# A change to a kernel

A Trainium2 kernel in raw Bass. Each change is traced through the code before it is run; then its result is given, and at the end why.

## The inputs

From the reference program:

~~~python
D_MODEL = 1024
BATCH = 1
SEQ = 512
DEPTH = 2
DEC_BATCH = 8
DEC_SEQ = 16
PAST_LEN = 256
CHUNK = 64
Q_BLOCK = 128
EPS = 1e-6
FOX_HEADS = 6
FOX_DIM = 64
FOX_W = FOX_HEADS * FOX_DIM
DSA_HEADS = 4
DSA_DIM = 64
DSA_W = DSA_HEADS * DSA_DIM
IDX_HEADS = 8
IDX_DIM = 32
TOPK_MAX = 256
MLA_HEADS = 6
MLA_Q_LORA = 256
MLA_KV_LORA = 128
MLA_NOPE = 64
MLA_ROPE = 32
MLA_V = 64
MLA_W = MLA_HEADS * MLA_V
ROPE_THETA = 10000.0
REL_BUCKETS = 32
REL_MAX_DIST = 128
D_FF = -(-8 * D_MODEL // (3 * 256)) * 256
IN_SPLITS = (FOX_W, FOX_W, FOX_W, FOX_HEADS,
             DSA_W, DSA_DIM, DSA_DIM, IDX_HEADS * IDX_DIM, IDX_DIM, IDX_HEADS,
             MLA_Q_LORA, MLA_KV_LORA, MLA_ROPE)
D_IN = sum(IN_SPLITS)
kernel_name = 'hybrid_streaming_encoder_step'
~~~

The reference program's inputs, by name, type and shape:

~~~text
x_prompt: float32 [1, 512, 1024]
x_sample: float32 [8, 16, 1024]
cache_fox_k: float32 [2, 8, 256, 6, 64]
cache_fox_v: float32 [2, 8, 256, 6, 64]
cache_fox_logf: float32 [2, 8, 256, 6]
cache_dsa_k: float32 [2, 8, 256, 64]
cache_dsa_v: float32 [2, 8, 256, 64]
cache_idx_k: float32 [2, 8, 256, 32]
cache_mla_ckv: float32 [2, 8, 256, 128]
cache_mla_kpe: float32 [2, 8, 256, 32]
rel_bias: float32 [32, 4]
norm_mix: float32 [2, 1024]
w_in: float32 [2, 1024, 2254]
fox_gq: float32 [2, 64]
fox_gk: float32 [2, 64]
fox_bf: float32 [2, 6]
dsa_gq: float32 [2, 64]
dsa_gk: float32 [2, 64]
idx_gk: float32 [2, 32]
mla_gqa: float32 [2, 256]
mla_wqb: float32 [2, 256, 576]
mla_gqn: float32 [2, 64]
mla_gqr: float32 [2, 32]
mla_gkv: float32 [2, 128]
mla_gkr: float32 [2, 32]
mla_wkvb: float32 [2, 128, 768]
mla_gkn: float32 [2, 64]
w_fox_out: float32 [2, 384, 1024]
w_dsa_out: float32 [2, 256, 1024]
w_mla_out: float32 [2, 384, 1024]
w_gate: float32 [2, 1024, 3072]
w_o: float32 [2, 1024, 1024]
norm_ffn: float32 [2, 1024]
w_ffn_in: float32 [2, 1024, 5632]
w_ffn_out: float32 [2, 2816, 1024]
~~~

## The kernel

This version passes the check below. Parts that the changes do not touch are left out, as marked.

~~~python
from contextlib import ExitStack
import concourse.bass as bass
from concourse import mybir
F32 = mybir.dt.float32
F32R = mybir.dt.float32r
BF16 = mybir.dt.bfloat16
ALU = mybir.AluOpType
ACT = mybir.ActivationFunctionType
AX = mybir.AxisListType
P = 128
D, DEPTH, SEQ, DECB, DECT, PAST = 1024, 2, 512, 8, 16, 256
FH, DH, MH, IH = 6, 4, 6, 8
HD, IDM, ROPE = 64, 32, 32
QL, KVL = 256, 128
DFF = 2816
TT = (SEQ + DECB * DECT) // P
PT_TILES = SEQ // P
NTOK = TT * P
HALF = NTOK // 2
KD = D // P
MD = HD + ROPE
# ... lines 22 to 24 left out
PAD = -K_SAMPLE % 8
# ... lines 26 to 89 left out
I_FOX, I_MLA, I_DSA = 0, len(FOX_ITEMS), len(FOX_ITEMS) + len(MLA_ITEMS)
ALL_ITEMS = FOX_ITEMS + MLA_ITEMS + DSA_ITEMS
N_ITEMS = len(ALL_ITEMS)
I_FOXS, I_MLAS, I_DSAS = I_MLA - DECB, I_DSA - DECB, N_ITEMS - DECB
# ... lines 94 to 96 left out
SIDE = [[] for _ in range(N_ITEMS + 6)]
# ... lines 98 to 105 left out
for _t in range(TT):
    SIDE[I_FOXS + 2 + _t].append(("mla_turn", _t))
    SIDE[I_FOXS + 1 + _t].append(("mla_norm", _t))
    SIDE[I_FOXS + _t].append(("mla_expand", _t))
    SIDE[I_FOXS - 1 + _t].append(("mla_latent", _t))
for _n in range(len(IX_JOBS)):
    SIDE[_n - _n % 2].append(("index", _n))
    SIDE[_n - _n % 2 + 1].append(("index_sum", _n))
for _n in range(len(PICKS)):
# ... lines 115 to 121 stand in the diff
_JOBS_OF = {"foxs_out": 1, "mlas_out": 1, "dsas_out": 1, "mla_streams": 1, "mla_turn": 4, "mla_absorb": 2, "mla_expand": 4, "mlas_keys": 2, "mla_latent": 1,
            "index": 1}
JOB, JOBS = {}, 0
DSA_ORDER = [TT - 1] + list(range(PT_TILES))
for _part, _jobs in ([(("dsa", _t), 2) for _t in DSA_ORDER] + [(("gate_sums", 0), 2), (("gate_past", 0), 1), (("weights", 0), 1)]
                     + [_part for _b in range(DECB) for _part in
                        [(("fox", _b - 2), 2)] * (0 <= _b - 2 < TT)]
                     + [(_p, 3 if _p == ("mla_expand", TT - 1) else _JOBS_OF[_p[0]]) for _side in SIDE for _p in _side if _p[0] in _JOBS_OF]):
    JOB[_part] = JOBS
# ... lines 131 to 136 left out
for _n, _item in enumerate(ALL_ITEMS):
    _sum += GATE_WEIGHT[_item[0]]
    while (len(GATE_AT) + 1 - GATE_FIRST) * _total <= (GATE_HALVES - GATE_FIRST) * _sum:
        GATE_AT.append(_n - _n % 2 if _n < I_FOXS else _n + 1 - _n % 2 if I_MLA <= _n < I_MLAS - 4
                       else _n + (_n == I_MLAS - 3))
assert len(GATE_AT) == GATE_HALVES
GATE_KEPT = 6
GATES_IN = [[_k for _k in range(GATE_HALVES) if GATE_AT[_k] == _n] for _n in range(N_ITEMS + 6)]
NORMED = [0]
for _item in ALL_ITEMS:
# ... lines 147 to 163 stand in the diff
}
ROOT, ROOT_WIDTHS = {}, []
for _part, _w in ([(("dsa", _t), 6) for _t in range(TT)] + [(("fox", _t), 12) for _t in range(TT)]
                  + [(("latent", _t), 3) for _t in range(TT)]
                  + [(_p, {"mla_expand": 18, "mlas_keys": 12}[_p[0]]) for _side in SIDE for _p in _side
# ... lines 169 to 173 left out
    def __init__(self, sem, per_layer=0, credit=0):
        self.sem, self.per_layer, self.credit = sem, per_layer, credit
    def at(self, layer, n):
        return layer * self.per_layer + (self.credit + n)
def build_program(nc, io):
    ctx = ExitStack()
    with ctx:
        def sig(name, per_layer=0, credit=0):
            return Signal(ctx.enter_context(nc.semaphore(name)), per_layer, credit)
# ... lines 183 to 187 left out
        def place(name, shape, off, dt=F32):
# ... lines 189 to 201 left out
        def home(name, shape, dt=F32, of=None, off=0):
            at = r_pool + HOME[of or name] + off
            width = 2 if dt == BF16 else 4
            for n in shape[1:]:
                width *= n
            assert at + width <= nc.sbuf_usable_end, name
            return place(name, shape, at, dt)
# ... lines 209 to 234 left out
        xn = home("xn", [P, 2, D])
# ... lines 236 to 240 left out
        relb = home("relb", [P, P])
# ... lines 242 to 256 left out
        p_qk = home("p_qk", [P, TT, 768])
        p_m = home("p_m", [P, TT, 416])
        p_v = home("p_v", [P, TT, 390])
        p_d = home("p_d", [P, TT, 384])
# ... lines 261 to 274 left out
        cumt = home("cumt", [102, SEQ])
# ... lines 276 to 279 left out
        qz = home("qz", [P, 2, FH // 2, 96])
# ... lines 281 to 285 left out
        gate_new = home("gate_new", [102, P], BF16)
        vc = [home(f"vc{k}", [P, 2, FH * HD], F32, "vc", 3072 * k) for k in range(2)]
        kpe = home("kpe", [P, TT, ROPE])
        ropet = home("ropet", [P, 2, MH, ROPE])
        ct = home("ct", [P, 2, 3, P])
        qa = home("qa", [P, 2, MH, MD])
        ka = home("ka", [P, 2, MH, MD])
        qa_new = home("qa_new", [P, MH * MD], F32, "qa", 2304)
        ka_new = home("ka_new", [P, MH * HD], F32, "ka", 2304)
        qt, kt = (home(n, [MD, FH, SEQ]) for n in ("qt", "kt"))
        mv = home("mv", [P, PT_TILES, MH, HD])
        av = home("av", [P, 2, P])
# ... lines 298 to 312 stand in the diff
        xt0 = home("xt0", [P, NTOK])
        xt13 = home("xt13", [P, 3, NTOK])
        relu = home("relu", [P, 2, 512])
        pen = home("pen", [P, 1152])
        sdec = home("sdec", [P, PAD + PAST + P])
        iktb = home("iktb", [P, 2, PAST])
        relus = home("relus", [P, 4, PAST + P])
        wz = home("wz", [P, DECB, P])
        zi = home("zi", [P, 2, P])
        expd = home("expd", [P, IH, DECT])
        bias = home("bias", [P, DH, 512])
# ... lines 324 to 338 left out
        ps = ctx.enter_context(nc.psum_tensor("ps", [P, 8, 512], F32))
# ... lines 340 to 366 left out
        it_scores, it_max, it_exp, it_sum, it_tr, it_pt, it_pv, it_out = (
            sig(n, N_ITEMS) for n in ("it_scores", "it_max", "it_exp", "it_sum", "it_tr", "it_pt", "it_pv", "it_out"))
        it_norm = sig("it_norm", NORMED[-1])
        tp_done, tp_out = sig("tp_done", JOBS), sig("tp_out", JOBS)
        dsa_ready, fox_ready, latent_ready = (sig(n, TT) for n in ("dsa_ready", "fox_ready", "latent_ready"))
        heads_ready, lat_ready, wkt_in = sig("heads_ready", TT), sig("lat_ready", DECB), sig("wkt_in", 16)
# ... lines 373 to 379 stand in the diff
        qz_ready, qzm_ready, zd_ready = (sig(n, DECB) for n in ("qz_ready", "qzm_ready", "zd_ready"))
        zi_ready, weights_ready, wz_ready = sig("zi_ready", 1), sig("weights_ready", 1), sig("wz_ready", 1)
        ix_done, ix_relu, ix_dec = (sig(n, DECB) for n in ("ix_done", "ix_relu", "ix_dec"))
# ... lines 383 to 385 left out
        dve_tick, pe_tick, pool_tick, sp_tick = (sig(n) for n in ("dve_tick", "pe_tick", "pool_tick", "sp_tick"))
        def rows_bcast(ap, n):
            return bass.AP(tensor=ap.tensor, offset=ap.offset, ap=[list(ap.ap[0]), [0, n]] + [list(x) for x in ap.ap[1:]])
# ... lines 389 to 399 left out
        def own_heads(at, b, src, pairs):
            cols = slice(SEQ + DECT * b, SEQ + DECT * b + DECT)
            return [(at[HD * e:HD * e + HD, 0:pairs, cols], stepped(src[HD * e:HD * e + HD, DECT * e:DECT * e + DECT], 2 * DECT, pairs))
                    for e in range(2)]
        SCALE = {"fox": HD ** -0.5, "mla": MD ** -0.5, "dsa": HD ** -0.5}
# ... lines 405 to 424 left out
        T_COPIED = 3
# ... lines 426 to 428 left out
        block = ctx.enter_context(nc.Block())
        def own_wait(eng, tick):
            eng.sem_inc(tick.sem, 1)
        @block.sync
        def _(sp):
            row = norm_row[:, :]
            strips = bass.AP(tensor=row.tensor, offset=row.offset, ap=[[32 * row.ap[0][0], 4], [1, D // 4]])
            sp.dma_start(strips, io["norms"][0].rearrange("(a n) -> a n", a=4)).then_inc(gnorm_in.sem, 16)
            sp.dma_start(onehot[:, :], io["onehot"]).then_inc(tab_in.sem, 16)
            sp.dma_start(relb[:, :], io["rel_bias"]).then_inc(tab_in.sem, 16)
# ... lines 439 to 441 left out
            for L in range(DEPTH):
# ... lines 443 to 456 left out
                def past(name, b):
# ... lines 458 to 460 left out
                for c in range(4 if L else 2, C_GATE):
                    chunk(c, c % 2, 2 * GROUPS[c // 4][1])
                    if c == 3 and L == 0:
                        load_gains(0)
                        sp.dma_start(masks_f32[:, :], io["masks"]).then_inc(masks_in.sem, 16)
                    if c == 8:
                        sp.wait_ge(w_used.sem, w_used.at(L, 2))
                        own_wait(sp, sp_tick)
                        sp.dma_start(lf_past[:, :, :, :], io["cache_fox_logf"][L]).then_inc(lf_in.sem, 16)
                    if c == 5:
                        sp.dma_start(wkv[:, :, :].rearrange("p h d -> p (h d)"), io["mla_wkvb"][L]).then_inc(wq_in.sem, 16)
                        sp.dma_start(wqb[:, :, :], io["mla_wqb"][L].rearrange("(k p) n -> p k n", p=P)).then_inc(wq_in.sem, 16)
                    if c == 4:
                        if L == 0:
                            sp.wait_ge(tab_early.sem, 1)
                            own_wait(sp, sp_tick)
                            sp.wait_ge(tab_late.sem, 1)
                            own_wait(sp, sp_tick)
                            sp.dma_start(io["bias_rows"].rearrange("h p n -> p h n"), bvec[:, :, :]).then_inc(tab_saved.sem, 16)
                            sp.wait_ge(masks_made.sem, 1)
                            own_wait(sp, sp_tick)
                        sp.wait_ge(y_out.sem, y_out.at(L, 0))
                        own_wait(sp, sp_tick)
                        sp.dma_start(iktb[:, :, :], io["cache_idx_kt"][L]).then_inc(iktb_in.sem, 16)
# ... lines 485 to 487 left out
                own_wait(sp, sp_tick)
                for t in range(TT):
                    sp.dma_start(out_rows("dsa_k", L, t), p_d[:, t, 256:320]).then_inc(store_dsa.sem, 16)
                    sp.dma_start(out_rows("dsa_v", L, t), p_d[:, t, 320:384]).then_inc(store_dsa.sem, 16)
                    sp.dma_start(out_rows("idx_k", L, t), p_i[:, t, 256:288]).then_inc(store_dsa.sem, 16)
                sp.wait_ge(fox_ready.sem, fox_ready.at(L, TT))
                own_wait(sp, sp_tick)
                sp.wait_ge(lf_log.sem, lf_log.at(L, 3))
                own_wait(sp, sp_tick)
# ... lines 497 to 501 left out
                def gate_store(k):
                    m, half = divmod(k, 2)
                    sp.wait_ge(g_moved.sem, g_moved.at(L, k + 1))
                    own_wait(sp, sp_tick)
                    sp.dma_start(io["gates"][m // 3, :, m % 3, half * HALF:(half + 1) * HALF], gst[:, half, :]).then_inc(g_out[half].sem, 16)
# ... lines 507 to 513 left out
                own_wait(sp, sp_tick)
                for t in range(TT):
                    sp.dma_start(out_rows("mla_ckv", L, t), p_m[:, t, QL:QL + KVL]).then_inc(store_mla.sem, 16)
                    sp.dma_start(out_rows("mla_kpe", L, t), kpe[:, t, :]).then_inc(store_mla.sem, 16)
                def fox_keys(b):
# ... lines 519 to 526 stand in the diff
                        at = lambda off, ap: bass.AP(tensor=rows.tensor, offset=h * P * NTOK + off, ap=ap)
                        sp.dma_start(bias[:, h, :], at(P - 1, [[NTOK - 1, P], [1, 512]])).then_inc(bias_in.sem, 16)
                        r = slice(h * DECT, (h + 1) * DECT)
                        sp.dma_start(biasd[r, 0:PAST], at(PAST - 1, [[NTOK - 1, DECT], [1, PAST]])).then_inc(bias_in.sem, 16)
                        sp.dma_start(biasd[r, PAST:PAST + P].rearrange("p (b t) -> p b t", t=DECT),
                                     at(SEQ - 1, [[NTOK - 1, DECT], [0, DECB], [1, DECT]])).then_inc(bias_in.sem, 16)
                def gates_back(n):
                    sp.dma_start(graw[n][:, :, :], io["gates"][n]).then_inc(g_in.sem, 16)
                for step in range(N_ITEMS + 2):
# ... lines 536 to 538 left out
                    if step == 6:
                        sp.wait_ge(store_dsa.sem, store_dsa.at(L, STORED * 3))
                        own_wait(sp, sp_tick)
                        sp.wait_ge(store_fox.sem, store_fox.at(L, STORED * 3))
                        own_wait(sp, sp_tick)
                        sp.wait_ge(store_mla.sem, store_mla.at(L, STORED * 2))
                        own_wait(sp, sp_tick)
                        sp.wait_ge(it_scores.sem, it_scores.at(L, 6))
                        own_wait(sp, sp_tick)
                        for b in range(4):
                            fox_keys(b)
                    if step == 12:
                        sp.wait_ge(it_max.sem, it_max.at(L, 12))
                        own_wait(sp, sp_tick)
                        for b in range(2):
                            sp.dma_start(vc[b][:, :, :], past("fox_v", b)).then_inc(vc_in[b].sem, 16)
                    b = step - (I_FOXS - 2)
                    if 4 <= b < DECB:
                        sp.wait_ge(it_scores.sem, it_scores.at(L, I_FOXS + b - 3))
                        own_wait(sp, sp_tick)
                        fox_keys(b)
                    b = step - (I_FOXS + 2)
                    if 2 <= b < DECB:
                        sp.wait_ge(it_pv.sem, it_pv.at(L, I_FOXS + b - 1))
                        own_wait(sp, sp_tick)
                        sp.dma_start(vc[b % 2][:, :, :], past("fox_v", b)).then_inc(vc_in[b % 2].sem, 16)
                    if step == 40:
                        sp.wait_ge(it_max.sem, it_max.at(L, 39))
# ... lines 567 to 573 stand in the diff
                    if 4 <= b < DECB:
# ... lines 575 to 587 stand in the diff
                        sp.wait_ge(it_max.sem, it_max.at(L, 70))
                        own_wait(sp, sp_tick)
                        sp.wait_ge(it_out.sem, it_out.at(L, 64))
                        own_wait(sp, sp_tick)
                        sp.dma_start(ktbd[0][:, :, :], io["cache_dsa_kt"][L, :, 0:4, :]).then_inc(ktbd_in[0].sem, 16)
                        sp.dma_start(dv_past[:, :, :, :], all_past("dsa_v")).then_inc(dv_in.sem, 16)
                    if step == 73:
                        sp.wait_ge(tp_out.sem, tp_out.at(L, JOB["mla_streams", 0] + 1))
                        own_wait(sp, sp_tick)
                        sp.dma_start(ktbd[1][:, :, :], io["cache_dsa_kt"][L, :, 4:8, :]).then_inc(ktbd_in[1].sem, 16)
                    if step == 73:
                        for half in range(2):
                            sp.wait_ge(g_out[half].sem, g_out[half].at(L, 16 * 3 * GATE_KEPT))
                            own_wait(sp, sp_tick)
                    if step in (73, 75, 77, 78, 79, 80):
                        sp.wait_ge(it_max.sem, it_max.at(L, step - 1))
                        own_wait(sp, sp_tick)
# ... lines 605 to 611 left out
                for n in range(KD - 2):
                    chunk(C_OUTS + 4 + n, n % 2)
                    if n == 1:
                        sp.wait_ge(y_used.sem, y_used.at(L, 9))
                        own_wait(sp, sp_tick)
                        if L:
                            sp.wait_ge(y_out.sem, y_out.at(L, 0))
                            own_wait(sp, sp_tick)
# ... lines 620 to 622 left out
                own_wait(sp, sp_tick)
                sp.dma_start(gnorm[:, :], io["norms"][2 * L + 1].partition_broadcast(P)).then_inc(gnorm_in.sem, 16)
                for c in range(C_O + 2, C_FF):
                    chunk(c, c % 2)
                def ff_chunk(c):
                    before = c - 4 if c >= C_FF + 6 else c - 2
                    if c < C_FF + 4 or c >= C_FF + 6:
                        sp.wait_ge(lo_made.sem, lo_made.at(L, MADE[before]))
                        own_wait(sp, sp_tick)
                    else:
                        sp.wait_ge(ln_tr.sem, ln_tr.at(L, 4 * TT))
                        own_wait(sp, sp_tick)
                    if before - before % 2 in FAST:
                        sp.wait_ge(sums_made.sem, sums_made.at(L, SUMS * (FAST.index(before - before % 2) + 1)))
                        own_wait(sp, sp_tick)
                    sp.dma_start(raw[raw_slot(c)][:, :], io["weights"][L, c]).then_inc(chunk_landed[raw_slot(c)].sem, 16)
# ... lines 639 to 641 left out
                own_wait(sp, sp_tick)
                sp.dma_start(gnorm[:, :], io["norms"][2 * L + 2].partition_broadcast(P)).then_inc(gnorm_in.sem, 16)
# ... lines 644 to 659 left out
        def _(pe):
# ... lines 661 to 677 left out
            def w_of(c):
                high, low = split_of(c)
                return (high, 0), (high, 1), (low, 0)
            for L in range(DEPTH):
# ... lines 682 to 768 left out
                def bank_of(j):
                    if j >= 2:
                        pe.wait_ge(tp_out.sem, tp_out.at(L, j - 1))
                    return 6 + j % 2
                def moved(j):
                    pe.wait_ge(tp_out.sem, tp_out.at(L, j))
                    own_wait(pe, pe_tick)
                def transposes(j, blocks):
# ... lines 777 to 783 stand in the diff
                    return bass.AP(tensor=a.tensor, offset=a.offset + n * P, ap=[list(a.ap[0]), [1, P]])
                def pair_scores(i):
                    kind, h, t, rows, blocks, width = item_shape(i)
                    if i >= 2:
# ... lines 788 to 793 left out
                    for e in range(2):
                        r = slice(HD * e, HD * e + HD)
                        mm = pe.matmul(ps[:, (i + e) % 3, 0:width], q[r, t * P:(t + 1) * P], k[r, 0:width], start=True, stop=not masked)
                        if not masked:
                            mm.then_inc(it_scores.sem, 1)
# ... lines 799 to 802 left out
                    if masked:
                        for e in range(2):
                            pe.matmul(ps[:, (i + e) % 3, t * P:width], msk("eye"), msk("causal" if kind == "fox" else "chunk"),
                                      start=False, stop=True).then_inc(it_scores.sem, 1)
                def scores(i):
# ... lines 808 to 812 left out
                    bank, past, new = i % 3, slice(0, PAST), slice(PAST, width)
# ... lines 814 to 822 left out
                    elif kind in ("foxs", "mlas"):
                        s = t % 2
                        if kind == "foxs":
                            if t == 0:
                                pe.wait_ge(gate_past_made.sem, gate_past_made.at(L, 1))
                            pe.wait_ge(ktb_in[t % 4].sem, ktb_in[t % 4].at(L, 16 * (t // 4 + 1)))
                            pe.wait_ge(qz_ready.sem, qz_ready.at(L, t + 1))
# ... lines 830 to 839 stand in the diff
                        for cols, keys in spans:
                            for pair in range(FH // 2):
                                r = slice(32 * pair, 32 * pair + 32)
                                pe.matmul(ps[r, bank, cols], q[:, s, pair, r], keys[:, pair, :], start=cols is past, stop=False)
# ... lines 844 to 861 left out
                    mm.then_inc(it_scores.sem, 1)
# ... lines 863 to 921 left out
                def beside(kind, n):
# ... lines 923 to 946 left out
                    if kind == "mla_turn":
                        pe.wait_ge(heads_ready.sem, heads_ready.at(L, n + 1))
                        if n < PT_TILES:
                            for m, src in enumerate((qa, ka)):
                                transposes(j + 2 * m, [src[:, s, h, :] for h in range(4)])
# ... lines 952 to 961 stand in the diff
                        transposes(j, [av[0:rows, s, :]])
                    if kind == "mla_streams":
                        moved(JOB["mlas_out", DECB - 1] + 1)
                        bank = bank_of(j)
                        for h in range(MH):
                            e, pair = h % 2, h // 2
# ... lines 968 to 970 left out
                    if kind == "mlas_keys":
                        pe.wait_ge(ctb_in[n % 4].sem, ctb_in[n % 4].at(L, 16 * (n // 4 + 1)))
# ... lines 973 to 1019 left out
                pe.matmul(ps[:, bank, 0:DECB], block(expd[:, :, :], 0), cst("bsel"), start=True, stop=True).then_inc(tp_done.sem, 1)
# ... lines 1021 to 1188 left out
        def _(act):
            def copy(dst, src, scale=1.0):
                return act.activation(dst, src, ACT.Copy, scale=scale)
# ... lines 1192 to 1194 left out
            for L in range(DEPTH):
# ... lines 1196 to 1262 left out
                def move(j, make):
                    act.wait_ge(tp_done.sem, tp_done.at(L, j + 1))
                    make(ps[:, 6 + j % 2, :]).then_inc(tp_out.sem, 1)
                def gate_move(k):
# ... lines 1267 to 1271 left out
                    if m >= 3 * GATE_KEPT:
                        dst = graw[m // 3][:, m % 3, half * HALF:(half + 1) * HALF]
                    else:
                        dst = gst[:, half, :]
                        if m:
                            act.wait_ge(g_out[half].sem, g_out[half].at(L, 16 * m))
                    copy(dst, ps[:, 5, 0:HALF]).then_inc(g_moved.sem, 1)
# ... lines 1279 to 1282 left out
                def as_blocks(b, n, rows=P):
                    return b[0:rows, 0:n * P].rearrange("p (k c) -> p k c", k=n)
                def exp(i):
# ... lines 1286 to 1290 left out
                    src = probs if kind[0:3] == "dsa" else ps
# ... lines 1292 to 1307 left out
                def outputs(i):
# ... lines 1309 to 1315 left out
                    else:
                        act.wait_ge(it_sum.sem, it_sum.at(L, i + 1))
                        over = mx[0:rows, i % 6, 3:4]
                        if kind == "dsas":
                            last = copy(av[0:rows, t % 2, :].rearrange("p (r d) -> p r d", r=2), rows_bcast(ps[0:rows, 4, 0:HD], 2), over)
                        else:
# ... lines 1322 to 1327 stand in the diff
                    if kind == "index":
                        w = (IX_JOBS[n][0] + 1) * P
                        if n < 2:
                            act.wait_ge(ix_dec.sem, ix_dec.at(L, DECB))
# ... lines 1332 to 1336 left out
                    if kind == "mla_expand":
# ... lines 1338 to 1349 left out
                        if n < PT_TILES:
                            move(j + 3, lambda b: copy(mv[:, n].rearrange("p h d -> p (h d)"), b[:, 0:384]))
                    if kind == "mla_turn" and n < PT_TILES:
                        move(j, heads_out(qt, 4, MD, n, 0, gcol[0:MD, 2:3]))
                        move(j + 1, heads_out(qt, 2, MD, n, 4, gcol[0:MD, 2:3]))
                        move(j + 2, heads_out(kt, 4, MD, n, 0))
# ... lines 1356 to 1366 stand in the diff
                        for m in range(2):
                            def k_parts(b):
                                copy(lat_scores[:, n % 3, m, :], b[:, 384:384 + MH * DECT])
                                return act.activation((sq_a, sq_b)[m][:, 0:384], b[:, 0:384], ACT.Square)
                            move(j + m, k_parts)
# ... lines 1372 to 1416 left out
                def index_relus(i):
# ... lines 1418 to 1420 left out
                    for j in range(4):
                        act.activation(relus[:, j, :], ps[:, j, 0:PAST + P], ACT.Relu).then_inc(ix_relu.sem, 1)
# ... lines 1423 to 1622 left out
        def _(dve):
# ... lines 1624 to 1632 left out
            for L in range(DEPTH):
                def step(ins):
                    dve.drain()
                    return ins
                def lo(c, slot, width=1024):
                    dve.wait_ge(hi_made.sem, hi_made.at(L, c + 1))
                    high, low = split_of(c)
                    dve.tensor_tensor(low[:, 0:width], raw[raw_slot(c)][:, 0:width], high[:, 0:width].bitcast(F32), ALU.subtract).then_inc(lo_made.sem, 1)
                def norm(q, added):
                    def rest(t):
                        for half in range(2):
                            j = 2 * t + half
                            dve.wait_ge(ln_hi.sem, ln_hi.at(L, 2 * TT * q + j + 1))
                            dst = slice(4 * half, 4 * half + 4), slice(t * P, (t + 1) * P)
# ... lines 1647 to 1712 left out
                def rope(dst, src, n, t):
                    a, b = ropet[:, 0, 0:n, :], ropet[:, 1, 0:n, :]
                    half = ROPE // 2
                    mul(a, src, rows_bcast(cst("cos", ROPE * t, ROPE * t + ROPE), n))
                    mul(b[:, :, 0:half], src[:, :, half:ROPE], rows_bcast(cst("sin", ROPE * t, ROPE * t + half), n))
                    step(mul(b[:, :, half:ROPE], src[:, :, 0:half], rows_bcast(cst("sin", ROPE * t + half, ROPE * t + ROPE), n)))
                    return dve.tensor_tensor(dst, a, b, ALU.add)
# ... lines 1720 to 1768 left out
                dve.scalar_tensor_tensor(gcol[0:HD, 2:3], gcol[0:HD, 2:3], SCALE["mla"], gcol[0:HD, 3:4], ALU.mult, ALU.mult)
                dve.scalar_tensor_tensor(gcol[:, 4:5], gcol[:, 4:5], SCALE["mla"], gcol[:, 3:4], ALU.mult, ALU.mult).then_inc(gcol_made.sem, 1)
# ... lines 1771 to 1794 left out
                for g in range(4):
                    for j in range(4):
                        src = xt13[IDM * g:IDM * g + IDM, 0:2, SEQ + 2 * DECT * j:SEQ + 2 * DECT * j + 2 * DECT]
                        dst = zi[IDM * j:IDM * j + IDM, :, DECT * g:DECT * g + DECT]
# ... lines 1799 to 1831 left out
                def maxima(i):
                    kind, h, t, rows, blocks, width = item_shape(i)
                    s = i % 3
                    src = ps[0:rows, s, 0:width]
                    dve.wait_ge(it_scores.sem, it_scores.at(L, i + 1))
                    if kind[0:3] == "dsa":
# ... lines 1838 to 1840 left out
                        dst = probs[0:rows, s, 0:width]
                        table = bias[:, h, 512 - width:512] if kind == "dsa" else biasd[:, :]
                        step(dve.scalar_tensor_tensor(dst, src, SCALE["dsa"], table, ALU.mult, ALU.add))
                        src = dst
# ... lines 1845 to 1860 left out
                def beside(kind, n):
                    s = n % 2
                    if kind == "index_sum":
# ... lines 1864 to 1866 left out
                        dve.wait_ge(tp_out.sem, tp_out.at(L, JOB["index", n] + 1))
# ... lines 1868 to 1875 left out
                    if kind == "pick":
# ... lines 1877 to 1880 left out
                        if last_round:
                            dst, src = (pen_streams[:, :], sdec[:, PAD:]) if t == "s" else (buf, buf)
                            step(dve.tensor_scalar(dst, src, PICK_AT, NEG, ALU.is_ge, ALU.mult)).then_inc(pen_ready.sem, 1)
                    if kind == "foxs":
                        if n == 0:
                            dve.wait_ge(fills_made.sem, fills_made.at(L, 3))
                        own_queries(qz[:, s, 0, :], qn_fox[:, :, :], n).then_inc(qz_ready.sem, 1)
                    if kind == "mla_expand":
                        dve.wait_ge(tp_out.sem, tp_out.at(L, JOB[kind, n] + 3))
# ... lines 1890 to 1895 left out
                    if kind == "mla_norm":
                        part = ("mla_expand", n)
                        rooted(part)
                        q, q_pe, k = qa[:, s, :, 0:HD], qa[:, s, :, HD:MD], ka[:, s, :, 0:HD]
                        step(mul(q_pe, q_pe, cols_bcast(root_of(part, 6, 12), ROPE)))
                        step(mul(q_pe, q_pe, rows_bcast(gn("gqr"), MH)))
                        if n < PT_TILES:
                            mul(q, q, cols_bcast(root_of(part, 0, 6), HD))
                            mul(k, k, cols_bcast(root_of(part, 12, 18), HD))
                            dve.tensor_copy(ka[:, s, :, HD:MD], rows_bcast(kpe[:, n, :], MH))
                            rope(q_pe, q_pe, MH, n).then_inc(heads_ready.sem, 1)
                        else:
                            dve.wait_ge(tp_done.sem, tp_done.at(L, JOB["mla_turn", n - 1] + 4))
                            mul(qa_new[:, 0:384].rearrange("p (h d) -> p h d", d=HD), q, cols_bcast(root_of(part, 0, 6), HD))
                            mul(ka_new[:, :].rearrange("p (h d) -> p h d", d=HD), k, cols_bcast(root_of(part, 12, 18), HD))
                            rope(qa_new[:, 384:576].rearrange("p (h d) -> p h d", d=ROPE), q_pe, MH, n).then_inc(heads_ready.sem, 1)
                        dve.drain()
                    if kind == "mlas_keys":
                        dve.wait_ge(tp_out.sem, tp_out.at(L, JOB[kind, n] + 2))
                        part = (kind, n)
# ... lines 1916 to 1921 stand in the diff
                        lat = lat_scores[:, n % 3, :, :].rearrange("p m (h t) -> p (m h) t", t=DECT)
                        mul(lat, lat, cols_bcast(root_of(part, 0, 12), DECT)).then_inc(lat_ready.sem, 1)
                        if n == 0:
# ... lines 1925 to 1931 stand in the diff
                        own_queries(zd[:, s, :], qtd[:, :, :], n).then_inc(zd_ready.sem, 1)
                def at_split(k0, nk, a):
                    dve.wait_ge(w_used.sem, w_used.at(L, C_OUTS))
                    dve.wait_ge(tp_out.sem, tp_out.at(L, JOB["mla_streams", 0] + 1))
                    dve.tensor_copy(h_hi[:, k0:k0 + nk, :], a[:, :, :])
                    dve.drain()
                    at_rest(k0, nk, a)
                def at_rest(k0, nk, a):
                    dve.tensor_tensor(h_lo[:, k0:k0 + nk, :], a[:, :, :], h_hi[:, k0:k0 + nk, :].bitcast(F32), ALU.subtract).then_inc(at_lo.sem, 1)
# ... lines 1941 to 1964 left out
                def mix_rest(n):
                    dve.wait_ge(mix_half.sem, mix_half.at(L, n + 1))
                    dve.tensor_tensor(mix_lo[:, n, :], mixacc[:, n % 2, :], mix_hi[:, n, :].bitcast(F32), ALU.subtract).then_inc(mix_ready.sem, 1)
                for n in range(KD):
# ... lines 1969 to 1972 left out
                    for j, dst in enumerate((acc, term, term)):
# ... lines 1974 to 1977 left out
                        last = mul(halves(dst), halves(graw[n][:, j, :]), two((3 * n + j) % 4)).then_inc(y_used.sem, 1)
                        if j == 0 and n:
                            mix_rest(n - 1)
                        dve.drain()
# ... lines 1982 to 2027 left out
                for half in range(2):
                    k, cols = slice(4 * half, 4 * half + 4), slice(P, T_COPIED * P)
# ... lines 2030 to 2140 left out
def lay_out_weights(i):
# ... lines 2142 to 2158 left out
    cols = [(0, 512), (512, 512)]
# ... lines 2160 to 2171 left out
    for w, rows in (("p", (1, SEQ)), ("s", (DECB, DECT)))
    for n, tail in (("fox_k", (FH, HD)), ("fox_v", (FH, HD)), ("fox_logf", (FH,)), ("dsa_k", (HD,)), ("dsa_v", (HD,)),
                    ("idx_k", (IDM,)), ("mla_ckv", (KVL,)), ("mla_kpe", (ROPE,)))]
def kernel(**inputs):
# ... lines 2176 to 2184 left out
        rows = a.reshape(DEPTH, 2, 4, 2, P, FH).transpose(0, 4, 1, 3, 2, 5).reshape(DEPTH, P, 2, 2, 4 * FH)
        for at in (0, 64, 96):
            w[..., at:at + 4 * FH] = rows
        return w
    arrays = {
        "x_prompt": i["x_prompt"], "x_sample": i["x_sample"], "consts": consts, "masks": masks, "onehot": np.tile(onehot, (DH, 1)),
        "rel_bias": np.repeat(i["rel_bias"].T.reshape(DH * 32, 1), P, 1),
        "weights": lay_out_weights(i),
        "gains": np.concatenate([i[n] for n in ("mla_gqa", "mla_gkv", "mla_gkr", "mla_gqr", "fox_gk", "dsa_gk", "idx_gk", "fox_bf")], 1),
        "norms": np.concatenate([np.stack([i["norm_mix"], i["norm_ffn"]], 1).reshape(2 * DEPTH, D), np.zeros((1, D), np.float32)]),
        "mla_wqb": i["mla_wqb"], "mla_wkvb": i["mla_wkvb"],
        "mla_wkvbt": np.ascontiguousarray(i["mla_wkvb"].reshape(DEPTH, KVL, MH // 2, 2, 2 * HD)[..., 0:HD].transpose(0, 3, 4, 2, 1)).reshape(DEPTH, P, MH // 2, KVL),
        "cache_fox_kt": keys_first(flat(i["cache_fox_k"])), "cache_fox_v": flat(i["cache_fox_v"]), "cache_fox_logf": gate_columns(i["cache_fox_logf"]),
# ... lines 2198 to 2204 stand in the diff
    arrays["gcol"] = np.stack([twice("fox_gq"), twice("dsa_gq"), np.concatenate([i["mla_gqn"], pad], 1), twice("mla_gkn"), twice("mla_gqn")], 2)
    nc = bacc.Bacc("TRN2", target_bir_lowering=False, num_devices=1, dynamic_dma_scratch_size=512)
    io = {n: nc.dram_tensor(f"in_{n}", a.shape, F32, kind="ExternalInput").ap() for n, a in arrays.items()}
    for n, shape in OUTPUTS:
        io[n] = nc.dram_tensor(f"out_{n}", shape, F32, kind="ExternalOutput").ap()
    io["bias_rows"] = nc.dram_tensor("bias_rows", (DH, P, NTOK), F32, kind="Internal").ap()
    io["gates"] = nc.dram_tensor("gates", (KD, P, 3, NTOK), F32, kind="Internal").ap()
# ... lines 2212 to 2214 left out
~~~

## The check

Each version is built for the chip and then run in the instruction-level simulator with its race detector on. The run must end, and the outputs must be finite and agree with the reference within bounds. A version can fail by a data race, a semaphore race, a deadlock, NaN or inf, wrong values, a read of memory that it has not written, or a refusal by the build. The simulator fills memory that was never written with NaN and refuses most reads of bytes that still belong to an earlier tile.

## Change 1, to the kernel above

~~~diff
--- before.py
+++ after.py
@@ -115,7 +115,9 @@
     SIDE[_n].append(("pick", _n))
 SIDE[I_DSA + 6].append(("mla_streams", 0))
 SIDE[I_MLAS - 10].append(("mla_absorb", 0))
-_ORDER = ("index_sum", "foxs_out", "mlas_out", "dsas_out", "mla_streams", "mla_turn", "mla_absorb", "mla_norm", "mlas_norm", "mla_expand", "mlas_keys", "mla_latent",
+for _k in range(2):
+    SIDE[I_MLAS - 13 + _k].append(("mla_rope", _k))
+_ORDER = ("index_sum", "foxs_out", "mlas_out", "dsas_out", "mla_streams", "mla_turn", "mla_rope", "mla_absorb", "mla_norm", "mlas_norm", "mla_expand", "mlas_keys", "mla_latent",
           "foxs", "dsas_keys", "index", "pick")
 for _side in SIDE:
     _side.sort(key=lambda part: _ORDER.index(part[0]))
@@ -147,17 +149,17 @@
     NORMED.append(NORMED[-1] + (_item[0] in ("fox", "mla", "dsa")))
 BRANCHES = ((0, 0, 3), (5, 3, 3), (3, 6, 2))
 HOME = {
-    "mix": 0, "th": 0, "cumt": 0, "rope_past0": 0, "qz": 0, "sdec": 0, "ktbd1": 0, "relb": 0, "olt": 2048,
+    "mix": 0, "th": 0, "cumt": 0, "qz": 0, "sdec": 0, "ktbd1": 0, "relb": 0, "olt": 2048,
     "grow": 2304, "p_m": 3328, "biasd": 5120, "ctb0": 6656, "ktbd0": 6656,
     "wkt": 8704, "lat_scores": 10240, "dv_past": 10752, "zi": 11648, "ka": 11648, "lfr": 12672, "bvec": 12672, "expd": 14720,
     "zd": 14848, "logf": 15232, "qzr": 15360, "at_dsa": 15360, "qf": 16256, "kn_mla": 16256, "qn_mla": 17792,
     "qrope": 19328, "ropet": 22400, "onehot": 22912, "gst": 23936, "bkrep": 26496, "at_fox": 26496, "ikrep": 29056,
     "masks_f32": 25472, "sq_a": 34176, "sq_b": 36480, "v_dsa": 38016, "kpe": 39296, "kt": 39936, "xt13": 39936,
     "gnorm": 40960, "g1": 40960, "ff_act": 45056, "act": 47616, "kf": 47616, "g3": 48640, "rope_new": 52224,
-    "qzm": 52736, "wz": 53760, "ktb0": 53760, "rope_past1": 55040, "ctb1": 57088, "g6": 56320, "p_d": 57856, "mv": 60032, "g7": 64000,
+    "qzm": 52736, "wz": 53760, "ktb0": 53760, "ctb1": 57088, "g6": 56320, "p_d": 57856, "mv": 60032, "g7": 64000,
     "qt": 66176, "relu": 66176, "g4": 71680, "p_i": 71904, "wkv": 78464, "g2": 79360, "wqb": 81536,
     "gate_new": 86144, "cum_new": 86400, "xt0": 87040, "sx": 88576, "qtd": 89600, "probs": 94720, "sg": 100864, "mixacc": 100864,
-    "p_qk": 100864, "bias": 100864, "qa": 100864, "ct": 105472, "xn": 105984, "rx": 105984, "ktb1": 108544,
+    "p_qk": 100864, "bias": 100864, "rope_raw": 100864, "rope_keys0": 81536, "rope_keys1": 142336, "rope_new_raw": 85632, "qa": 100864, "ct": 105472, "xn": 105984, "rx": 105984, "ktb1": 108544,
     "at_mla": 109056, "x_squares": 114176, "ub": 114176, "gate_past1": 116224, "g5": 116736,
     "vc": 116736, "ckvc": 116736, "sums": 118272, "lf_past": 118272, "cum_past": 120192, "qn_fox": 122880, "probs_t": 124928, "iktb": 124928, "relus": 126976, "x_sb": 126464, "gate_past0": 124416, "pen": 133120,
     "av": 137728, "ckv_new": 138752, "g0": 139264, "p_v": 139264, "q_lat": 139264, "kn_fox": 147072,
@@ -298,15 +300,16 @@
         olt = home("olt", [P, MH, P])
         ckv_new = home("ckv_new", [P, KVL])
         qn_mla, kn_mla = (home(n, [P, FH // 2, P]) for n in ("qn_mla", "kn_mla"))
-        qrope = home("qrope", [ROPE, MH, P])
-        rope_new = home("rope_new", [ROPE, P])
-        rope_past = [home(f"rope_past{k}", [ROPE, PAST], F32, f"rope_past{k // 2}", 1024 * (k % 2)) for k in range(4)]
+        qrope = home("qrope", [3 * ROPE, MH, P])
+        rope_new, rope_new_raw = home("rope_new", [3 * ROPE, P], F32R), home("rope_new_raw", [3 * ROPE, P])
+        rope_raw = home("rope_raw", [3 * ROPE, DECB, PAST])
+        rope_keys = [home(f"rope_keys{k}", [3 * ROPE, DECB // 2, PAST], F32R) for k in range(2)]
         ckvc = home("ckvc", [P, DECB, 2, KVL])
         lat_scores = home("lat_scores", [P, 3, 2, MH * DECT])
         wkt, q_lat = home("wkt", [P, MH // 2, KVL]), home("q_lat", [P, MH, P])
         ctb = [home(f"ctb{k}", [P, PAST], F32, f"ctb{k // 2}", 1024 * (k % 2)) for k in range(4)]
         qzm = home("qzm", [P, 2, MH // 2, 96])
-        qzr = home("qzr", [ROPE, 2, 96])
+        qzr = home("qzr", [3 * ROPE, 2, 96], F32R)
         bkrep = home("bkrep", [P, TT, 2, HD])
         ikrep = home("ikrep", [P, TT, 4, IDM])
         qtd = home("qtd", [P, 2, NTOK])
@@ -373,7 +376,8 @@
         lf_abs, lf_log = sig("lf_abs", 1), sig("lf_log", 3)
         lfr_made, grow_made = sig("lfr_made", 1), sig("grow_made", 1)
         vc_in = [sig(f"vc_in{k}", 16 * DECB // 2) for k in range(2)]
-        ktb_in, ctb_in, rope_in = ([sig(f"{n}{k}", 16 * DECB // 4) for k in range(4)] for n in ("ktb_in", "ctb_in", "rope_in"))
+        ktb_in, ctb_in = ([sig(f"{n}{k}", 16 * DECB // 4) for k in range(4)] for n in ("ktb_in", "ctb_in"))
+        rope_in, rope_high, rope_split = sig("rope_in", 16), sig("rope_high", 2), sig("rope_split", 2)
         ckvc_in, cn_made = sig("ckvc_in", 16), sig("cn_made", 1)
         iktb_in, lf_in, gate_past_made = sig("iktb_in", 16), sig("lf_in", 16), sig("gate_past_made", 1)
         dv_in, ktbd_in = sig("dv_in", 16), [sig(f"ktbd_in{k}", 16) for k in range(2)]
@@ -519,8 +523,6 @@
                     sp.dma_start(ktb[b % 4][:, :, :], io["cache_fox_kt"][L, b].rearrange("(r p) n -> p r n", p=P)).then_inc(ktb_in[b % 4].sem, 16)
                 def latents(b):
                     sp.dma_start(ctb[b % 4][:, :], io["cache_mla_ckvt"][L, b]).then_inc(ctb_in[b % 4].sem, 16)
-                def rope_keys(b):
-                    sp.dma_start(rope_past[b % 4][:, :], io["cache_mla_kpet"][L, :, b, :]).then_inc(rope_in[b % 4].sem, 16)
                 def bias_tables():
                     rows = io["bias_rows"]
                     for h in range(DH):
@@ -567,7 +569,7 @@
                         own_wait(sp, sp_tick)
                         for b in range(4):
                             latents(b)
-                            rope_keys(b)
+                        sp.dma_start(rope_raw[:, :, :], io["cache_mla_kpet"][L]).then_inc(rope_in.sem, 16)
                         sp.dma_start(wkt[:, :, :], io["mla_wkvbt"][L]).then_inc(wkt_in.sem, 16)
                         sp.dma_start(ckvc[:, :, :, :], all_past("mla_ckv")).then_inc(ckvc_in.sem, 16)
                     b = step - (I_MLAS - 5)
@@ -575,13 +577,10 @@
                         sp.wait_ge(tp_done.sem, tp_done.at(L, JOB["mlas_keys", b - 4] + 2))
                         own_wait(sp, sp_tick)
                         latents(b)
-                    b = step - (I_MLAS - 2)
-                    if 4 <= b < DECB:
-                        sp.wait_ge(it_scores.sem, it_scores.at(L, I_MLAS + b - 3))
-                        own_wait(sp, sp_tick)
-                        rope_keys(b)
                     if step == 47:
                         sp.wait_ge(it_max.sem, it_max.at(L, 46))
+                        own_wait(sp, sp_tick)
+                        sp.wait_ge(rope_split.sem, rope_split.at(L, 2))
                         own_wait(sp, sp_tick)
                         bias_tables()
                     if step == 71:
@@ -777,7 +776,7 @@
                     bank = bank_of(j)
                     own_wait(pe, pe_tick)
                     for n, src in enumerate(blocks):
-                        rows, cols = src.shape[0], src.shape[-1]
+                        rows, cols = src.shape[0], src.shape[-1] * (src.shape[1] if len(src.shape) > 2 else 1)
                         last = pe.transpose(ps[0:cols, bank, n * P:n * P + rows], src, cst("ident", 0, rows, rows))
                     last.then_inc(tp_done.sem, 1)
                 def block(a, n):
@@ -830,10 +829,11 @@
                         else:
                             pe.wait_ge(lat_ready.sem, lat_ready.at(L, t + 1))
                             own_wait(pe, pe_tick)
-                            pe.wait_ge(rope_in[t % 4].sem, rope_in[t % 4].at(L, 16 * (t // 4 + 1)))
+                            if t == 0:
+                                pe.wait_ge(rope_split.sem, rope_split.at(L, 2))
                             pe.wait_ge(qzm_ready.sem, qzm_ready.at(L, t + 1))
                         if kind == "mlas":
-                            pe.matmul(ps[0:rows, bank, past], qzr[:, s, :], rope_past[t % 4][:, :], start=True, stop=False)
+                            pe.matmul(ps[0:rows, bank, past], qzr[:, s, :], rope_keys[t // 4][:, t % 4, :], start=True, stop=False)
                             for m in range(2):
                                 pe.matmul(ps[0:rows, bank, m * P:(m + 1) * P], lat_scores[:, t % 3, m, :], ident, start=False, stop=False)
                         q, spans = (qz, ((past, ktb[t % 4]), (new, kn_fox))) if kind == "foxs" else (qzm, ((new, kn_mla),))
@@ -952,10 +952,10 @@
                                 transposes(j + 2 * m + 1, [src[:, s, h, :] for h in range(4, 6)])
                         else:
                             transposes(j, [block(qa_new[:, :], pair) for pair in range(3)])
-                            rope_cols = [qa_new[:, 384 + ROPE * h:384 + ROPE * h + ROPE] for h in range(MH)]
+                            rope_cols = [rows_bcast(qa_new[:, 384 + ROPE * h:384 + ROPE * h + ROPE], 3) for h in range(MH)]
                             transposes(j + 1, rope_cols[0:4])
                             transposes(j + 2, rope_cols[4:6])
-                            transposes(j + 3, [block(ka_new[:, :], pair) for pair in range(3)] + [kpe[:, TT - 1, :]])
+                            transposes(j + 3, [block(ka_new[:, :], pair) for pair in range(3)] + [rows_bcast(kpe[:, TT - 1, :], 3)])
                     if kind in ("foxs_out", "mlas_out", "dsas_out"):
                         i, rows = {"foxs_out": (I_FOXS, 96), "mlas_out": (I_MLAS, 96), "dsas_out": (I_DSAS, DH * DECT)}[kind]
                         pe.wait_ge(it_out.sem, it_out.at(L, i + n + 1))
@@ -1322,6 +1322,9 @@
                             last = copy(av[0:rows, t % 2, :], ps[0:rows, 4, 0:P], over)
                     last.then_inc(it_out.sem, pair_done(i))
                 def beside(kind, n):
+                    if kind == "mla_rope":
+                        act.wait_ge(rope_in.sem, rope_in.at(L, 16))
+                        copy(rope_keys[n][:, :, :], rope_raw[:, 4 * n:4 * n + 4, :]).then_inc(rope_high.sem, 1)
                     if (kind, n) not in JOB:
                         return
                     j, s = JOB[kind, n], n % 2
@@ -1356,11 +1359,12 @@
                         move(j + 3, heads_out(kt, 2, MD, n, 4))
                     if kind == "mla_turn" and n == PT_TILES:
                         move(j, lambda b: copy(qn_mla[:, :, :], as_blocks(b, 3), gcol[:, 4:5]))
-                        move(j + 1, lambda b: copy(qrope[:, 0:4, :], as_blocks(b, 4, ROPE), SCALE["mla"]))
-                        move(j + 2, lambda b: copy(qrope[:, 4:6, :], as_blocks(b, 2, ROPE), SCALE["mla"]))
+                        move(j + 1, lambda b: copy(qrope[:, 0:4, :], as_blocks(b, 4, 3 * ROPE), SCALE["mla"]))
+                        move(j + 2, lambda b: copy(qrope[:, 4:6, :], as_blocks(b, 2, 3 * ROPE), SCALE["mla"]))
                         def new_keys(b):
                             copy(kn_mla[:, :, :], as_blocks(b, 3))
-                            return copy(rope_new[:, :], b[0:ROPE, 384:512])
+                            copy(rope_new_raw[:, :], b[0:3 * ROPE, 384:512])
+                            return copy(rope_new[:, :], b[0:3 * ROPE, 384:512])
                         move(j + 3, new_keys)
                     if kind == "mlas_keys":
                         act.wait_ge(sq_sum.sem, sq_sum.at(L, ROOT[kind, n]))
@@ -1916,6 +1920,14 @@
                         sums_of(part, 0, sq_a[:, 0:384], HD)
                         step(sums_of(part, 6, sq_b[:, :], HD))
                         roots_of(part, [(0, 12, 1.0 / HD)])
+                    if kind == "mla_rope":
+                        strip = slice(ROPE, 2 * ROPE)
+                        if n == 0:
+                            dve.wait_ge(tp_out.sem, tp_out.at(L, JOB["mla_turn", TT - 1] + 4))
+                            dve.tensor_tensor(rope_new[strip, :], rope_new_raw[strip, :], rope_new[strip, :].bitcast(F32), ALU.subtract)
+                        dve.wait_ge(rope_high.sem, rope_high.at(L, n + 1))
+                        dve.tensor_tensor(rope_keys[n][strip, :, :], rope_raw[strip, 4 * n:4 * n + 4, :], rope_keys[n][strip, :, :].bitcast(F32),
+                                          ALU.subtract).then_inc(rope_split.sem, 1)
                     if kind == "mlas_norm":
                         part = ("mlas_keys", n)
                         rooted(part)
@@ -1925,7 +1937,10 @@
                             dve.wait_ge(fills_made.sem, fills_made.at(L, 4))
                         own_queries(qzm[:, s, 0, :], qn_mla[:, :, :], n)
                         dst = qzr[:, s, :].rearrange("p (h t) -> p h t", h=MH)
-                        dve.tensor_copy(dst, qrope[:, :, DECT * n:DECT * n + DECT]).then_inc(qzm_ready.sem, 1)
+                        src, low = qrope[:, :, DECT * n:DECT * n + DECT], slice(2 * ROPE, 3 * ROPE)
+                        step(dve.tensor_copy(dst, src))
+                        dve.drain()
+                        dve.tensor_tensor(dst[low], src[low], dst[low].bitcast(F32), ALU.subtract).then_inc(qzm_ready.sem, 1)
                     if kind == "dsas_keys":
                         if n >= 2:
                             dve.wait_ge(it_scores.sem, it_scores.at(L, I_DSAS + n - 1))
@@ -2198,7 +2213,7 @@
         "cache_dsa_kt": np.tile(i["cache_dsa_k"].transpose(0, 3, 1, 2), (1, 2, 1, 1)), "cache_dsa_v": i["cache_dsa_v"],
         "cache_idx_kt": i["cache_idx_k"].reshape(DEPTH, 4, 2, PAST, IDM).transpose(0, 1, 4, 2, 3).reshape(DEPTH, P, 2, PAST),
         "cache_mla_ckv": i["cache_mla_ckv"], "cache_mla_ckvt": keys_first(i["cache_mla_ckv"]),
-        "cache_mla_kpet": np.ascontiguousarray(i["cache_mla_kpe"].transpose(0, 3, 1, 2)),
+        "cache_mla_kpet": np.tile(i["cache_mla_kpe"].transpose(0, 3, 1, 2), (1, 3, 1, 1)),
     }
     twice = lambda n: np.concatenate([i[n], i[n]], 1)
     pad = np.full((DEPTH, HD), MD ** -0.5, np.float32)
~~~

### Trace

**Step 1. Inventory.**
- SIDE: `("mla_rope", 0/1)` added at `I_MLAS - 13` and `I_MLAS - 12`, and to `_ORDER`.
- HOME: `rope_past0/1` leave. `rope_raw`, `rope_keys0/1` and `rope_new_raw` arrive.
- Buffers: `qrope`, `rope_new` and `qzr` grow to 96 partitions. `rope_new`, `qzr` and `rope_keys` are F32R.
- Signals: the four `rope_in` become one. `rope_high` and `rope_split` are new, 2 per layer.
- SP: one load of `rope_raw` at step 40. The per-stream reload and its `it_scores` wait go. Step 47 also waits on `rope_split`.
- PE: `transposes` computes `cols` for 3-D sources, rope sources are broadcast 3 times, and the score matmul reads `rope_keys`.
- ACT: rounding copies and wider moves. DVE: subtractions for `rope_new`, `rope_keys` and `qzr`.
- Host: `cache_mla_kpet` tiled 3 times.

**Step 2. Item numbers.** Fox has 6·4 prompt items plus 8 streams, if items follow head and tile as `item_shape` suggests. This gives I_FOXS = 24, I_MLA = 32, I_MLAS = 56 and I_DSA = 64. The new parts sit at 43 and 44, and `mla_turn 4` sits at 30.

**Step 3. Arithmetic of the three strips.** Queries hold high, high, low; keys hold high, low, high. A 96-row contraction gives qh·kh + qh·kl + ql·kh. The key low comes from `strip = slice(ROPE, 2 * ROPE)`, the query low from `slice(2 * ROPE, 3 * ROPE)`. Only ql·kl is missing, which is tiny. The host array is (2, 96, 8, 256), matching `[3 * ROPE, DECB, PAST]`. Stream 0 reads `rope_keys[0][:, 0, :]`, stream 3 reads `[0][:, 3]`, and stream 7 reads `[1][:, 3]`; ACT copies `4n..4n+3`, so the mapping holds.

**Step 4. `rope_raw` bytes.** 8·256·4 = 8192 gives 100864..109056. This crosses `qa` (to 105472), `ct` (to 108544) and the first 512 bytes of `ktb1`. Can step 40 overwrite live data? The load follows `it_max.at(L, 39)`, so scores through item 38 are complete, including fox streams 24..31 that read `ktb`. `mla_turn 4` reads `qa_new` on PE at step 30, and `mla_expand 4`, at step 28, is the last printed use in the latent series. PE matmuls complete in program order. The end touches `at_mla` at 109056 exactly. `p_qk` stores were awaited at step 6. `sg` and `rx` share these bytes, but their uses are left out.

**Step 5. The end of `rope_raw`.** `bias` occupies the same 8192 bytes and is loaded at step 47. ACT's copy raises `rope_high`, DVE waits on it and raises `rope_split`, and SP waits for 2 before `bias_tables()`. Both readers are therefore covered.

**Step 6. `rope_keys0` and `rope_new_raw`.** 4·256·4 = 4096 gives 81536..85632; 512 more reaches 86144, where `gate_new` begins. `wqb` is 2·576·4 = 4608, exactly the same range. ACT first writes there in `mla_turn 4`, after waiting for `tp_done` of that transpose, which follows the expansion's PE reads. `g2` covers 79360..87040; the printed loading steps 73 and later wait on `it_max.at(L, step - 1)`, past items 56..63. The next layer's `wqb` load comes behind that.

**Step 7. `rope_keys1`.** The range is 142336..146432. `q_lat` ends at 139264 + 3072 = 142336, and `p_v` reaches 147064. Last `p_v` use is fox item 31; ACT writes at step 44, after its own output work for that item. SP awaited the `p_v` stores at step 6 before the rope load that ACT waits for. `g0` ends at 146944 and is subject to the late gate loads.

**Step 8. Widened small buffers.** `qzr` is 768 bytes, 15360..16128, below `kn_mla` at 16256. `ka_new` reaches 15488, but PE transposed it at step 30 and `mlas_norm` is much later. `rope_new` is 52224..52736, ending where `qzm` begins. `qrope` is 19328..22400, ending where `ropet` begins. Free-byte sizes are unchanged for these three; the added partitions are written in full.

**Step 9. Transposes.** `rows_bcast` of [128, 32] gives [128, 3, 32], so `cols` = 96. Four blocks fill 512 columns of one bank, and two fill 256. The kpe block lands at 384..511, which `b[0:3 * ROPE, 384:512]` reads. Partitions come from dim 0 only and the step-0 dimension stays inside the row, consistent with the Trainium skill's page SBUF — State Buffer. Whether the builder's transpose accepts a 3-D source is not printed; no shown rule forbids it.

**Step 10. ACT moves and DVE wait.** `new_keys` writes `kn_mla`, `rope_new_raw` and `rope_new`; the last copy raises `tp_out`. DVE waits for job + 4, the fourth of four jobs, so all three copies are behind it: ACT is strict FIFO. The DVE subtraction uses starts 32, 32, 32 for output and inputs, hence one quadrant.

**Step 11. DVE read after write in `qzr`.** The Trainium skill's VectorE page warns that back-to-back DVE instructions do not make such a read safe. Here `step(dve.tensor_copy(dst, src))` issues a drain and a second drain follows, so the low-strip read sees the copy. All low operands start at 64. The increment moved to the last instruction. Slot reuse at n = 2 depends on the `it_scores` wait in `maxima`, which the diff leaves in place.

**Step 12. Semaphores.** `rope_in` gains 16 per layer and ACT waits for 16. `rope_high` values are 1 and 2 in layer 0, then 3 and 4 in layer 1. PE waits for 2 at t == 0, covering both halves and the earlier `rope_new` subtraction; later streams follow in PE order. Since one load replaces eight, no reload needs the removed `it_scores` wait. Latent reloads keep their `tp_done` wait.

**Step 13. Deadlock.** SP step 40 needs maxima through item 38. DVE at 43 needs ACT at 43, which needs that load. SP at 47 needs DVE at 44, earlier than the `it_max` 46 it already awaits. No cycle appears. `mla_rope` is absent from `_JOBS_OF`, so ACT handles it before the `not in JOB` return.

**Step 14. F32R operands.** Each F32R buffer is written by ACT or DVE with an F32R output, and subtrahends use `.bitcast(F32)`, as `lo` does. The left-out `rope_new` matmul would pair two 96-row F32R operands, if it still uses `qzr`.

**Step 15. Weighing.** No certain fault was found. The riskiest access is the step-40 load over `qa`, `ct` and `ktb1`, closed by `sp.wait_ge(it_max.sem, it_max.at(L, 39))`; its reuse is closed by the `rope_split` wait. Remaining doubt lies in builder acceptance of the broadcast transpose and in unseen users of the overlaid bytes. The forecast is a pass.

Verdict before the run: it passes the check (chance of passing: 79 in 100).

### Result

The version was refused by the build.

~~~text
AssertionError: matmul: the stationary operand (lhsT) lowers to [[576, 128], [0, 3], [1, 32]], which must be a [K, M] pattern with exactly one free dimension (got 3 dims including the partition dim); slice or rearrange lhsT so its free dims merge (the compiler back end: "RHS AP can only have one free dimension")
  line 658, in build_program: @block.tensor
  line 1069, in _: beside(kind, n)
  line 956, in beside: transposes(j + 1, rope_cols[0:4])
  line 780, in transposes: last = pe.transpose(ps[0:cols, bank, n * P:n * P + rows], src, cst("ident", 0, rows, rows))
~~~

## Trying a fix

The message refuses the stationary operand [[576, 128], [0, 3], [1, 32]]: 128 rows of `qa_new` at a pitch of 576, then two free dimensions where one is allowed. `rows_bcast` inserts `[0, n]`; a step of 0 three times followed by 32 unit steps cannot merge into one run of 96. The line of the change at fault is `rope_cols = [rows_bcast(..., 3) ...]`. Step 9 raised only a doubt about it. The same slip waits in `rows_bcast(kpe[:, TT - 1, :], 3)`. With the ACT moves as they are, a repair must still fill PSUM partitions 0 to 95, but from operands with one free dimension, such as 32-column ones. Writing each strip separately to partitions 0, 32 and 64 needs no new buffer, while copies in SBUF would. The stream scores already place 32-column matmuls with `ps[r, bank, cols]`; an identity as moving operand makes that a transpose.

~~~diff
--- before.py
+++ after.py
@@ -773,10 +773,14 @@
                     pe.wait_ge(tp_out.sem, tp_out.at(L, j))
                     own_wait(pe, pe_tick)
-                def transposes(j, blocks):
+                def transposes(j, blocks, strips=1):
                     bank = bank_of(j)
                     own_wait(pe, pe_tick)
                     for n, src in enumerate(blocks):
-                        rows, cols = src.shape[0], src.shape[-1] * (src.shape[1] if len(src.shape) > 2 else 1)
-                        last = pe.transpose(ps[0:cols, bank, n * P:n * P + rows], src, cst("ident", 0, rows, rows))
+                        rows, cols = src.shape[0], src.shape[-1]
+                        copies = strips if cols == ROPE else 1
+                        for e in range(copies):
+                            out = ps[cols * e:cols * e + cols, bank, n * P:n * P + rows]
+                            eye = cst("ident", 0, rows, rows)
+                            last = pe.transpose(out, src, eye) if copies == 1 else pe.matmul(out, src, eye, start=True, stop=True)
                     last.then_inc(tp_done.sem, 1)
                 def block(a, n):
@@ -953,8 +957,8 @@
                         else:
                             transposes(j, [block(qa_new[:, :], pair) for pair in range(3)])
-                            rope_cols = [rows_bcast(qa_new[:, 384 + ROPE * h:384 + ROPE * h + ROPE], 3) for h in range(MH)]
-                            transposes(j + 1, rope_cols[0:4])
-                            transposes(j + 2, rope_cols[4:6])
-                            transposes(j + 3, [block(ka_new[:, :], pair) for pair in range(3)] + [rows_bcast(kpe[:, TT - 1, :], 3)])
+                            rope_cols = [qa_new[:, 384 + ROPE * h:384 + ROPE * h + ROPE] for h in range(MH)]
+                            transposes(j + 1, rope_cols[0:4], 3)
+                            transposes(j + 2, rope_cols[4:6], 3)
+                            transposes(j + 3, [block(ka_new[:, :], pair) for pair in range(3)] + [kpe[:, TT - 1, :]], 3)
                     if kind in ("foxs_out", "mlas_out", "dsas_out"):
                         i, rows = {"foxs_out": (I_FOXS, 96), "mlas_out": (I_MLAS, 96), "dsas_out": (I_DSAS, DH * DECT)}[kind]
~~~

Every stationary operand of these jobs now has one free dimension of 32 or 128. The three strips fill partitions 0 to 95 at the columns that the ACT moves read, and `tp_done` still rises once per job, on the last PE write. Nothing accumulates, so the start flags do no harm. The build stopped in the PE block, so faults in the later ACT and DVE blocks, such as the F32R subtractions or overlaid bytes, may still show. A pass is more likely than not. Chance of passing: 70 in 100.

The patched version passed the check.

The run confirms that the patched version builds and passes the whole check, so the later ACT and DVE lines were built too; it was not run on a chip. The patch cures the fault and keeps all three strips. Each rope block now takes three PE calls instead of one, so seven become 21 in each layer, and these are matmuls against the identity instead of transposes. The `kpe` block, mended alongside, was not tested alone.

## Why change 1 failed

A stationary operand may have exactly one free dimension; the rule comes from the message. The Trainium skill's page "TensorE: Matmul & The Clock Gate" supplies the link: a transpose is a matmul with its transpose mode on, so its source falls under that rule. Before the change, the rope sources were plain slices of 32 contiguous columns, and `block` built `[list(a.ap[0]), [1, P]]`, which kept these lines inside it.

On a chip. The build refuses this version, so no program exists and nothing reaches a chip.

The trace in hindsight. Step 9 went wrong. It computed `cols` = 96 correctly and checked that dim 0 carries the partitions, then closed on "no shown rule forbids it". The SBUF page it leaned on governs where partitions come from, not how many free dimensions a stationary operand may have. Acceptance of the broadcast was therefore assumed, and step 15 carried it as mere residual doubt. Step 15's forecast of a pass was wrong for that reason.

The printed code gave a warning. The other transpose sources printed are flat in the free direction: `src[:, s, h, :]`, `av[0:rows, s, :]` and the `block` slices. The change had to alter `cols` to admit a 3-D source, so it introduced a new operand form. That sets it apart from those precedents, though the exact limit is the builder's.

The byte ranges recounted in steps 4 and 6 to 8 hold, and the patched version leaves them as they are. Its run showed no second fault.

To carry over. When a change makes a broadcast or otherwise multi-dimensional view the stationary operand of a matmul, or the source of a TensorE transpose, which becomes the stationary operand, write out its lowered pattern and check that the free dimensions merge into one. A step of 0 never merges with a following run of 32, so here the repeats could exist in memory or, as in the patch, be written one at a time to their own output partitions.
